# Attention softmax: dividing the first thirteen probability tiles by their row sums on ScalarE instead of VectorE, with two new semaphores

A Trainium2 kernel in raw Bass, reviewed for correctness before it was run.

## The reference

~~~python
import jax, jax.numpy as jnp
from jax import lax
import numpy as np
D_MODEL = 2048
BATCH = 1
SEQ = 256
DEPTH = 2
GRID_W = 64
CTX_LEN = 256
N_MIXERS = 2
N_HEADS = 16
N_KV_HEADS = 4
HEAD_DIM = D_MODEL // N_HEADS
KV_GROUP = N_HEADS // N_KV_HEADS
KV_DIM = N_KV_HEADS * HEAD_DIM
QKV_DIM = D_MODEL + 2 * KV_DIM
ROPE_THETA = 10000.0
Q_BLOCK = 128
N_FOURIER_GROUPS = 8
FOURIER_GROUP_DIM = D_MODEL // N_FOURIER_GROUPS
D_FF = 4 * D_MODEL
N_MOD = 6
EPS = 1e-6
N_ATTN_LAYERS = (DEPTH + N_MIXERS - 1) // N_MIXERS
N_FOURIER_LAYERS = DEPTH // N_MIXERS
kernel_name = "hybrid_gqa_fourier_dit_block"
def rms_norm(x, g):
    xf = x.astype(jnp.float32)
    y = xf * lax.rsqrt(jnp.mean(xf * xf, axis=-1, keepdims=True) + EPS)
    return (y * g.astype(jnp.float32)).astype(x.dtype)
def modulate(h, shift, scale):
    return h * (1 + scale) + shift
def axial_rope_angles(n_tokens):
    rows = n_tokens // GRID_W
    row = jnp.broadcast_to(jnp.arange(rows)[:, None], (rows, GRID_W)).reshape(-1)
    col = jnp.broadcast_to(jnp.arange(GRID_W)[None, :], (rows, GRID_W)).reshape(-1)
    n_freq = HEAD_DIM // 4
    inv_freq = ROPE_THETA ** (-jnp.arange(n_freq, dtype=jnp.float32) / n_freq)
    ang = jnp.concatenate([row.astype(jnp.float32)[:, None] * inv_freq,
                           col.astype(jnp.float32)[:, None] * inv_freq], axis=-1)
    return jnp.cos(ang), jnp.sin(ang)
def apply_rope(x, cos, sin):
    xp = x.astype(jnp.float32).reshape(x.shape[:-1] + (HEAD_DIM // 2, 2))
    x0, x1 = xp[..., 0], xp[..., 1]
    c = cos[None, :, None, :]
    s = sin[None, :, None, :]
    out = jnp.stack([x0 * c - x1 * s, x0 * s + x1 * c], axis=-1)
    return out.reshape(x.shape).astype(x.dtype)
def project_kv(h, w_kv, k_gain):
    b, n, _ = h.shape
    kv = h @ w_kv
    k, v = jnp.split(kv, 2, axis=-1)
    k = rms_norm(k.reshape(b, n, N_KV_HEADS, HEAD_DIM), k_gain)
    v = v.reshape(b, n, N_KV_HEADS, HEAD_DIM)
    return k, v
def project_qkv(h, w_qkv, q_gain, k_gain):
    b, n, _ = h.shape
    q = rms_norm((h @ w_qkv[:, :D_MODEL]).reshape(b, n, N_HEADS, HEAD_DIM), q_gain)
    k, v = project_kv(h, w_qkv[:, D_MODEL:], k_gain)
    return q, k, v
def latent_attention(q_lat, k_lat, v_lat, k_ctx, v_ctx):
    b, s = q_lat.shape[:2]
    n_blocks = s // Q_BLOCK
    qb = jnp.moveaxis(q_lat.reshape(b, n_blocks, Q_BLOCK, N_KV_HEADS, KV_GROUP, HEAD_DIM), 1, 0)
    scale = HEAD_DIM ** -0.5
    def one_block(q):
        logits = jnp.concatenate([
            jnp.einsum('bqkgd,bskd->bkgqs', q, k_lat),
            jnp.einsum('bqkgd,bskd->bkgqs', q, k_ctx)], axis=-1).astype(jnp.float32) * scale
        p = jax.nn.softmax(logits, axis=-1).astype(v_lat.dtype)
        return (jnp.einsum('bkgqs,bskd->bqkgd', p[..., :s], v_lat)
                + jnp.einsum('bkgqs,bskd->bqkgd', p[..., s:], v_ctx))
    o = lax.map(one_block, qb)
    return jnp.moveaxis(o, 0, 1).reshape(b, s, D_MODEL)
def context_attention(q_ctx, k_ctx, v_ctx):
    b, l = q_ctx.shape[:2]
    q = q_ctx.reshape(b, l, N_KV_HEADS, KV_GROUP, HEAD_DIM)
    logits = jnp.einsum('bqkgd,bskd->bkgqs', q, k_ctx).astype(jnp.float32) * (HEAD_DIM ** -0.5)
    p = jax.nn.softmax(logits, axis=-1).astype(v_ctx.dtype)
    return jnp.einsum('bkgqs,bskd->bqkgd', p, v_ctx).reshape(b, l, D_MODEL)
def fourier_mix(h, w_o):
    b, n, _ = h.shape
    hg = h.astype(jnp.float32).reshape(b, n, N_FOURIER_GROUPS, FOURIER_GROUP_DIM)
    y = jnp.fft.fftn(hg, axes=(1, 3), norm="ortho").real
    return y.reshape(b, n, D_MODEL).astype(h.dtype) @ w_o
def sq_relu_mlp(h, w1, w2):
    return jnp.square(jax.nn.relu(h @ w1)) @ w2
def setup_inputs(seed: int = 0) -> dict:
    key = jax.random.key(seed)
    ks = jax.random.split(key, 16)
    f32 = jnp.float32
    def normal(k, shape, std):
        return jax.random.normal(k, shape, f32) * std
    return {
        "x": normal(ks[0], (BATCH, SEQ, D_MODEL), 1.0),
        "c": normal(ks[1], (BATCH, D_MODEL), 1.0),
        "ctx": normal(ks[2], (BATCH, CTX_LEN, D_MODEL), 1.0),
        "c_ctx": normal(ks[3], (D_MODEL,), 1.0),
        "ada_w": normal(ks[4], (DEPTH, D_MODEL, N_MOD * D_MODEL), 0.02),
        "ada_b": normal(ks[5], (DEPTH, N_MOD * D_MODEL), 0.05),
        "norm_mix_g": 1.0 + normal(ks[6], (DEPTH, D_MODEL), 0.02),
        "norm_mlp_g": 1.0 + normal(ks[7], (DEPTH, D_MODEL), 0.02),
        "attn_w_qkv": normal(ks[8], (N_ATTN_LAYERS, D_MODEL, QKV_DIM), D_MODEL ** -0.5),
        "attn_q_norm_g": 1.0 + normal(ks[9], (N_ATTN_LAYERS, HEAD_DIM), 0.02),
        "attn_k_norm_g": 1.0 + normal(ks[10], (N_ATTN_LAYERS, HEAD_DIM), 0.02),
        "attn_w_o": normal(ks[11], (N_ATTN_LAYERS, D_MODEL, D_MODEL), D_MODEL ** -0.5),
        "fourier_w_o": normal(ks[12], (N_FOURIER_LAYERS, D_MODEL, D_MODEL), D_MODEL ** -0.5),
        "mlp_w1": normal(ks[13], (DEPTH, D_MODEL, D_FF), D_MODEL ** -0.5),
        "mlp_w2": normal(ks[14], (DEPTH, D_FF, D_MODEL), D_FF ** -0.5),
        "final_norm_g": 1.0 + normal(ks[15], (D_MODEL,), 0.02),
    }
def reference(x, c, ctx, c_ctx, ada_w, ada_b, norm_mix_g, norm_mlp_g, attn_w_qkv, attn_q_norm_g,
              attn_k_norm_g, attn_w_o, fourier_w_o, mlp_w1, mlp_w2, final_norm_g):
    cos, sin = axial_rope_angles(x.shape[1])
    silu_c = jax.nn.silu(c)
    silu_cc = jax.nn.silu(c_ctx)
    for i in range(DEPTH):
        mixer = i % N_MIXERS
        j = i // N_MIXERS
        ctx_read_later = any(l % N_MIXERS == 0 for l in range(i + 1, DEPTH))
        mod_lat = (silu_c @ ada_w[i] + ada_b[i])[:, None, :]
        sh1, sc1, g1, sh2, sc2, g2 = jnp.split(mod_lat, N_MOD, axis=-1)
        mod_ctx = silu_cc @ ada_w[i] + ada_b[i]
        csh1, csc1, cg1, csh2, csc2, cg2 = jnp.split(mod_ctx, N_MOD, axis=-1)
        h_lat = modulate(rms_norm(x, norm_mix_g[i]), sh1, sc1)
        if mixer == 0 or ctx_read_later:
            h_ctx = modulate(rms_norm(ctx, norm_mix_g[i]), csh1, csc1)
        if mixer == 0:
            q_l, k_l, v_l = project_qkv(h_lat, attn_w_qkv[j], attn_q_norm_g[j], attn_k_norm_g[j])
            q_l = apply_rope(q_l, cos, sin)
            k_l = apply_rope(k_l, cos, sin)
            if ctx_read_later:
                q_c, k_c, v_c = project_qkv(h_ctx, attn_w_qkv[j], attn_q_norm_g[j], attn_k_norm_g[j])
                o_ctx = context_attention(q_c, k_c, v_c) @ attn_w_o[j]
            else:
                k_c, v_c = project_kv(h_ctx, attn_w_qkv[j][:, D_MODEL:], attn_k_norm_g[j])
            o_lat = latent_attention(q_l, k_l, v_l, k_c, v_c) @ attn_w_o[j]
        else:
            o_lat = fourier_mix(h_lat, fourier_w_o[j])
            if ctx_read_later:
                o_ctx = fourier_mix(h_ctx, fourier_w_o[j])
        x = x + g1 * o_lat
        x = x + g2 * sq_relu_mlp(modulate(rms_norm(x, norm_mlp_g[i]), sh2, sc2), mlp_w1[i], mlp_w2[i])
        if ctx_read_later:
            ctx = ctx + cg1 * o_ctx
            ctx = ctx + cg2 * sq_relu_mlp(modulate(rms_norm(ctx, norm_mlp_g[i]), csh2, csc2),
                                          mlp_w1[i], mlp_w2[i])
    return rms_norm(x, final_norm_g)
_drawn_inputs = setup_inputs
def setup_inputs(seed=0):
    import zlib
    import numpy as np
    out = dict(_drawn_inputs(seed))
    spreads = {}
    factors = {'norm_mix_g': 8.0,
     'norm_mlp_g': 2.786,
     'attn_q_norm_g': 8.0,
     'attn_k_norm_g': 8.0,
     'final_norm_g': 2.774}
    for name, (base, spread) in spreads.items():
        noise = np.random.default_rng([zlib.crc32(name.encode()), seed]).standard_normal(out[name].shape)
        drawn = base * np.exp(spread * noise) if base else spread * noise
        out[name] = __import__('jax').numpy.asarray(drawn.astype(out[name].dtype))
    for name, factor in factors.items():
        out[name] = (out[name] * factor).astype(out[name].dtype)
    return out
~~~

## The kernel before

This version passed the check below.

Parts that the change does not touch are left out, as marked.

~~~python
from contextlib import ExitStack
import numpy as np
import concourse.bass as bass
from concourse import mybir
F32 = mybir.dt.float32
F32R = mybir.dt.float32r
ALU = mybir.AluOpType
ACT = mybir.ActivationFunctionType
AX_X = mybir.AxisListType.X
P = 128
D = 2048
KT = D // P
T = 256
HEADS, KV_HEADS, HD = 16, 4, 128
D_FF = 8192
FT = D_FF // P
GRID_W = 64
EPS = 1e-6
ROOT_D = float(D) ** 0.5
ROOT_HD = float(HD) ** 0.5
SCALE = float(HD) ** -0.5
NC = 1024
RAW = 3
SPLIT = 4
LOOKAHEAD = 4
QKV = 48
P_WO = (24, 168)
P_UP = (40, 184)
P_DOWN = (104, 248)
SUMS = [(0, 2), (0, 3), (0, 4), (1, 0), (0, 5), (1, 1), (1, 2), (1, 3), (1, 4), (1, 5)]
ROWS = {0: 0, 4: 1, 6: 2, 9: 3}
COLS = {3: 0, 5: 1, 7: 2, 8: 3}
LAID = {3: 6, 5: 7, 7: 8, 8: 9}
FOURIER_STEPS = (1, 3, 4, 6, 7, 11, 13, 15, 19, 21, 23)
UP_STEPS = {0: (3, 4, 5), 1: (9,)}
ADA_AFTER = (1, 2, 4, 5, 7, 8, 10, 11)
# ... lines 37 to 50 left out
    p = max(p for p in range(24) if products_before(p) <= r)
    return p, column_block(p), r - products_before(p)
def product_bank(r):
    return r % 6 if r < 48 else (0, 1, 3, 4, 5, 0, 1, 3, 4, 5, 0, 1, 3, 0, 1, 3)[r - 48]
def bank_before(r):
    return max(m for m in range(r) if product_bank(m) == product_bank(r))
def start_slot(n):
    return n if n < 7 else (n - 7) % 3
def vector_slot(i):
    if i < 8:
        return (7, 3)[i % 2]
    if 16 <= i < 48:
        return early_slot(i - 16)
    return i % 2
def early_slot(j):
    return (4, 5, 7, 2, 7, 2, 10, 10)[j] if j < 8 else (0, 8, 1, 9)[j % 4] if j < 16 else (8, 0, 9, 1)[j % 4]
EARLY_TENSOR = ((0, 1, 2, 3, 4, 5, 6, 7, 8, 10, 12, 14), (17, 19, 21, 23, 25, 27, 29, 31))
EARLY_VECTOR = ((9, 11, 13, 15), (16, 18, 20, 22, 24, 26, 28, 30))
def before_early(j):
    return max(p for p in range(j) if early_slot(p) == early_slot(j))
def tensor_count(j):
    return 32 + sum(p <= j for p in EARLY_TENSOR[0] + EARLY_TENSOR[1]) + (j >= KT)
def folded(v):
    return 32 + sum(len(EARLY_TENSOR[w]) + 1 for w in range(v))
def vector_halves(j):
    return 2 * sum(p <= j for p in EARLY_VECTOR[0] + EARLY_VECTOR[1])
def start_count(n):
    return sum(start_slot(m) == start_slot(n) for m in range(n + 1))
def vector_count(i):
    return sum(start_slot(m) == vector_slot(i) for m in range(32)) + sum(vector_slot(m) == vector_slot(i) for m in range(i + 1))
def summed_before(i):
    return i if i < 16 else i - 32
BLOCKED = (0, 2)
HEADS_AT = (1, 3, 7, 9, 11, 13)
ROTATE_AT = (0, 2, 5, 7, 9, 11)
SQUARES_AT = (0, 2, 3, 5)
WOVEN_SPLITS = (4, 8, 11, 12, 16, 21, 22, 25, 29, 33, 36)
WO_BANKS = (0, 1, 4, 5, 6, 7, 0, 1)
def ops_at(q):
    return tuple((j, 1) for j in range(8)) if q in BLOCKED else ((0, 2), (2, 2), (4, 2), (6, 1), (7, 1))
def ops_before(q):
    return sum(len(ops_at(p)) for p in range(q))
def full_before(q):
    return sum(4 if p in BLOCKED else 7 for p in range(q))
def row_count(v, b):
    return 4 * ROWS[v] + b + 1
def row_full(v):
    return row_count(v, 3)
V_C, V_CC, V_MIX, V_MLP = 0, 16, 32, 64
N_MISC = 96
def layer_block(nc, x, c, ctx_in, c_ctx, ada_w, ada_b, norm_mix_g, norm_mlp_g, w_qkv, q_g, k_g, w_o,
                fourier_w, w1, w2, final_g, ident_in, rope_in, dft_in, out):
    stack = ExitStack()
    base = [(nc.sbuf_base + 31) // 32 * 32]
    def place(name, shape, dt, at):
        return nc.alloc_sbuf_tensor_at(name, shape, dt, offset=at)
    def sb(name, shape, dt=F32):
        at = base[0]
        base[0] += (int(np.prod(shape[1:])) * 4 + 31) // 32 * 32
        return place(name, shape, dt, at)
    x_tm = sb("x_tm", [P, 2, D])
    hh_at = base[0]
    hh = sb("hh", [P, KT, 2, T], F32R)
    xT = place("xT", [P, KT, 2, T], F32, hh_at)[:, :, 1, :]
    h_hi, h_lo = hh[:, :, 0, :], hh[:, :, 1, :]
    shared = base[0]
    base[0] += 65536
# ... lines 118 to 169 left out
    probT = place("probT", [P, 2, 4, T], F32, shared + 24576)
    prob = place("prob", [P, 3, 2 * T], F32, shared + 32768)
    nmax = place("nmax", [P, 32, 4], F32, shared + 38912)
    sum_down = place("sum_down", [P, D], F32, shared + 36864)
    def sum_of(v):
# ... lines 175 to 191 left out
    ps = stack.enter_context(nc.psum_tensor("ps", [P, 8, 512], F32))
    def sem(name):
        return stack.enter_context(nc.semaphore(name))
    raw_in = [sem(f"raw_in{i}") for i in range(RAW)]
    ada_in = [sem(f"ada_in{i}") for i in range(11)]
    c_in = sem("c_in")
    small_in = sem("small_in")
    x_in = sem("x_in")
    ctx_rows_in = sem("ctx_rows_in")
    rope_in_sem = sem("rope_in_sem")
    dft_in_sem = sem("dft_in_sem")
    ones_set = sem("ones_set")
    silu_zero = sem("silu_zero")
    c_T = sem("c_T")
    pick_ready = sem("pick_ready")
    c_ready = sem("c_ready")
    ada_mm = sem("ada_mm")
    rows_copied = sem("rows_copied")
    col_mm = sem("col_mm")
    prod_done = sem("prod_done")
    acc_out = sem("acc_out")
    acc_add = sem("acc_add")
    xs_done = sem("xs_done")
    xss_ready = sem("xss_ready")
    xroot_ready = sem("xroot_ready")
    xn_made = sem("xn_made")
    x_T = sem("x_T")
    x_T_out = sem("x_T_out")
    ctx_T = sem("ctx_T")
    ctx_T_out = sem("ctx_T_out")
    tab_ready = sem("tab_ready")
    turn_done = sem("turn_done")
    head_sq_done = sem("head_sq_done")
    k_root = sem("k_root")
    q_root = sem("q_root")
    epi_done = sem("epi_done")
    head_T = sem("head_T")
    head_T_out = sem("head_T_out")
    col_T = sem("col_T")
    rows_T = sem("rows_T")
    early_ready = sem("early_ready")
    early_used = sem("early_used")
    row_T = sem("row_T")
    row_ready = sem("row_ready")
    bias_in = sem("bias_in")
    biased = sem("biased")
    hi_ready = sem("hi_ready")
    lo_ready = sem("lo_ready")
    slice_done = sem("slice_done")
    ada_used = sem("ada_used")
    mod_ready = sem("mod_ready")
    vec_T = sem("vec_T")
    vec_ready = sem("vec_ready")
    sig_ready = sem("sig_ready")
    silu_ready = sem("silu_ready")
    start_mods = sem("start_mods")
    a_ready = sem("a_ready")
    eps_set = sem("eps_set")
    mod_done = sem("mod_done")
    hhi_ready = sem("hhi_ready")
    h_ready = sem("h_ready")
    dve_step = sem("dve_step")
    score_ready = sem("score_ready")
    max_ready = sem("max_ready")
    exp_ready = sem("exp_ready")
    prob_ready = sem("prob_ready")
    probT_ready = sem("probT_ready")
    probT_out = sem("probT_out")
    pv_ready = sem("pv_ready")
# ... lines 261 to 422 left out
    def _(act):
        def split_hi(s):
# ... lines 425 to 435 left out
            elif s >= SPLIT:
                act.wait_ge(prod_done, products_before((s - SPLIT) // 2 + 1) if s < QKV + 2 else 64)
            act.activation(w_slot(s)[0], raw[:, piece % RAW, s % 2, :], ACT.Copy).then_inc(hi_ready, 1)
        def accumulator(cb, tt):
            return (k_acc[:, tt, :], v_acc[:, tt, :])[cb - 4] if cb >= 4 else q_acc[:, tt, 512 * cb:512 * (cb + 1)]
# ... lines 441 to 470 left out
        for i in range(8):
            act.wait_ge(x_T, i + 1)
            act.activation(xT[:, 2 * i:2 * i + 2, :], ps[:, i % 4, :].rearrange("p (a t) -> p a t", a=2),
                           ACT.Copy).then_inc(x_T_out, 1)
        def rows_out(g):
            act.wait_ge(ada_mm, 8 * g + 8)
            if g:
                act.wait_ge(col_mm, g)
            act.activation(ada_rows[:, :], ps[:, 6 + g % 2, :], ACT.Copy).then_inc(rows_copied, 1)
        def shape(g, n):
            src, dst, shift = ((xT, h_hi, mod_col), (ctxT, hc_hi, modc_col))[n]
# ... lines 482 to 484 left out
            for kt in range(4 * g, 4 * g + 4):
                act.activation(src[:, kt, :], src[:, kt, :], ACT.Identity, bias=shift[:, kt:kt + 1],
                               scale=a_col[:, n, kt:kt + 1]).then_inc(mod_done, 1)
            act.wait_ge(mod_done, 4 * (2 * g + n + 1))
            act.activation(dst[:, 4 * g:4 * g + 4, :], src[:, 4 * g:4 * g + 4, :], ACT.Copy).then_inc(hhi_ready, 1)
        def first_copy(r):
            p, cb, tt = product_at(r)
            act.wait_ge(prod_done, r + 1)
            act.activation(accumulator(cb, tt), ps[:, product_bank(r), :], ACT.Copy).then_inc(acc_out, 1)
        def head_squares(tile, src, sums):
            for h in range(4):
# ... lines 496 to 514 left out
        def heads_out(i, bank):
# ... lines 516 to 519 left out
            else:
                b, tt = (i - 4) // 2, i % 2
                dst = qT[:, 4 * b:4 * b + 4, tt * P:(tt + 1) * P]
            act.activation(dst, src, ACT.Copy).then_inc(head_T_out, 1)
        rows_out(0)
        shape(0, 0)
# ... lines 526 to 565 left out
        split_hi(47)
        act.wait_ge(ada_mm, tensor_count(1))
        heads_out(4, 6)
        q_squares(1, 0)
        q_squares(1, 1)
        q_roots(1, 1)
        heads_out(5, 7)
        def row_out(i, blocks, bank0):
            row = ada_sum if i == 6 else g_row
            for b in blocks:
                act.wait_ge(row_T, row_full(6) if i == 6 else row_count(i, b))
                act.activation(row[:, 512 * b:512 * (b + 1)], ps[:, bank0 + b, :], ACT.Copy).then_inc(row_ready, 1)
        def rows_early(v):
            act.wait_ge(ada_mm, folded(v))
            if v == 2:
                act.wait_ge(col_mm, 5)
            act.activation(ada_rows[:, :], ps[:, 2, :], ACT.Copy).then_inc(rows_copied, 1)
        for n in range(38):
            if n < 32:
                h, tt = n // 2, n % 2
                act.wait_ge(max_ready, n + 1)
                if n >= 3:
                    act.wait_ge(probT_ready, n - 2)
                act.activation(prob[:, n % 3, :], ps[:, 4 + n % 2, :], ACT.Exp, bias=nmax[:, n, 1:2],
                               scale=q_rs[:, h, tt:tt + 1], accum_out=nmax[:, n, 2:3]).then_inc(exp_ready, 1)
            if n >= 5 and n % 2 == 1 and n < 37:
                h = (n - 5) // 2
                act.wait_ge(pv_ready, h + 1)
                if h == 0:
                    act.wait_ge(ada_mm, tensor_count(5))
                if h == 12:
                    act.wait_ge(ada_mm, folded(1))
                act.activation(h_hi[:, h, :], ps[:, 7, 0:T], ACT.Copy).then_inc(o_hi_ready, 1)
            m = n - 2
            if 0 <= m < 32:
                h, tt = m // 2, m % 2
                act.wait_ge(probT_ready, m + 1)
                if h >= 2:
                    act.wait_ge(pv_ready, h - 1)
                act.activation(probT[:, h % 2, :, tt * P:(tt + 1) * P],
                               ps[:, turned_bank(m), :].rearrange("p (s q) -> p s q", s=4), ACT.Copy).then_inc(probT_out, 1)
            if n in HEADS_AT:
                heads_out(6 + HEADS_AT.index(n), 7)
            if n + 1 in WOVEN_SPLITS:
                split_hi(QKV + WOVEN_SPLITS.index(n + 1))
            if n == 22:
                rows_early(1)
            if n in (16, 18, 20, 22):
                row_out(0, ((n - 16) // 2,), 7 - (n - 16) // 2)
            if n in SQUARES_AT:
                q_squares(2 + SQUARES_AT.index(n) // 2, SQUARES_AT.index(n) % 2)
            if n == 13:
                q_roots(2, 2)
            if n == 4:
                act.wait_ge(ada_mm, tensor_count(5))
                act.dma_start(g_row[0:1, :], ada_b[0:1, 2 * D:3 * D]).then_inc(bias_in, 16)
        split_hi(59)
        def square_banks(q, j, n):
            tt, nb, bank = bank_at(q, j)
            op, base = ops_at(q).index((j, n)), ops_before(q)
            act.wait_ge(x_blk, 8 * q + j + n)
            if q in BLOCKED:
                if base + op >= 2:
                    act.wait_ge(sq_done, base + max(op - 1, 0))
                part, at = nb, 512 * (op % 2)
            else:
                act.wait_ge(sq_done, base + min(op, 3))
# ... lines 633 to 635 left out
        def root_of(q, tt):
            act.wait_ge(ss_ready, 2 * q + tt + 1)
            act.activation(rstd[:, tt, 1:2], rstd[:, tt, 0:1], ACT.Sqrt, bias=eps_col[:, 2:3],
                           scale=1.0 / D).then_inc(root_ready, 1)
        def modulate(q, i, bank, shift, gained):
            act.wait_ge(xT_ready, 8 * q + i + 1)
# ... lines 642 to 645 left out
            for k in range(2):
                kt = 2 * i + k
                act.activation(hT[:, i % 4, k, :], ps[:, bank, k * T:(k + 1) * T], ACT.Identity, bias=shift[:, kt:kt + 1],
                               scale=a_col[:, q + 2, kt:kt + 1]).then_inc(hT_ready, 1)
        def scaled(tt, blocks):
            act.wait_ge(inverted, tt + 1)
            for b in blocks:
                cols = slice(512 * b, 512 * (b + 1))
                act.activation(y_rows[:, tt, cols], y_rows[:, tt, cols], ACT.Copy, scale=rstd[:, tt, 1:2]).then_inc(fin_act, 1)
        def stage_end(q, next_first):
            if q not in BLOCKED:
# ... lines 657 to 659 left out
                if q == 1:
                    act.wait_ge(rows_T, LAID[7] - 5)
                    act.activation(ada_rows[:, :], ps[:, 7, :], ACT.Copy).then_inc(rows_copied, 1)
                if q == 3:
                    scaled(0, range(4))
                square_banks(q, 4, 2)
                square_banks(q, 6, 1)
            else:
                if q == 2:
                    act.wait_ge(rows_T, LAID[8] - 5)
                    act.activation(ada_rows[:, :], ps[:, 2, :], ACT.Copy).then_inc(rows_copied, 1)
                square_banks(q, 6, 1)
                root_of(q, 0)
# ... lines 673 to 681 left out
        for l in range(2):
            if l == 1:
# ... lines 684 to 687 left out
                for g in range(9):
                    if g < 8:
                        for nt in range(2):
                            act.wait_ge(z_mm, 2 * g + nt + 1)
                            if g >= 2:
                                act.wait_ge(y_mm, g - 1)
                            act.activation(z_hi[:, g % 2, nt], z_bank(g, nt), ACT.Copy).then_inc(zhi_ready, 1)
                    if g + 2 < 8:
                        modulate(1, g + 2, 6 + g % 2, shift, 10)
                    if g >= 1:
                        act.wait_ge(y_mm, g)
                        act.activation(h_hi[:, 2 * g - 2:2 * g, :], ps[:, 4 + (g - 1) % 2, :].rearrange("p (a t) -> p a t", a=2),
                                       ACT.Copy, scale=1.0 / T).then_inc(yhi_ready, 1)
                    if 2 <= g < 6:
                        split_hi(2 * P_WO[1] + g - 2)
# ... lines 703 to 724 left out
            def b_half(blk):
                bank0 = 4 * (blk % 2)
                rows = u[:, 4 * blk:4 * blk + 4, :]
                act.wait_ge(slice_done, 2 * P_UP[l] - QKV + 8 * (blk + 1))
                act.activation(rows, ps[:, bank0:bank0 + 4, T:2 * T], ACT.Copy).then_inc(b_out, 1)
            def relu_square(blk):
                rows = u[:, 4 * blk:4 * blk + 4, :]
# ... lines 732 to 735 left out
            for s in range(128):
# ... lines 737 to 749 left out
                if s in turns(l) and turns(l)[s] in LAID:
                    v = turns(l)[s]
                    act.wait_ge(rows_T, LAID[v] - 5)
                    act.activation(ada_rows[:, :], ps[:, 4 * ((blk + 1) % 2), :], ACT.Copy).then_inc(rows_copied, 1)
                if s in turns(l) and turns(l)[s] in ROWS:
                    row_out(turns(l)[s], range(4), 4 * ((blk + 1) % 2))
            first = 2 * P_DOWN[l]
            def u_hi(i):
# ... lines 758 to 761 left out
                slot = 2 * (i % 8)
                act.activation(h_hi[:, slot:slot + 2, :], u[:, 2 * i:2 * i + 2, :], ACT.Copy).then_inc(uhi_ready, 1)
            act.wait_ge(u_ready, 16 * l + 15)
            for i in range(3):
# ... lines 766 to 772 left out
            for s in range(124):
# ... lines 774 to 781 left out
                if l == 0 and s == 104:
                    act.wait_ge(dft_in_sem, 16)
                    act.activation(dft_hi[:, :, :], dft[:, :, :], ACT.Copy).then_inc(dft_hi_ready, 1)
                if l == 0 and s == 44:
                    act.wait_ge(ulo_ready, 8)
                    act.dma_start(late_row[0:1, :], ada_b[1:2, 2 * D:3 * D]).then_inc(bias_in, 16)
                if l == 1 and s == 80:
                    act.wait_ge(ulo_ready, 32 + 8)
                    act.dma_start(late_row[:, :], final_g.partition_broadcast(P)).then_inc(fin_in, 16)
            stage_end(2 * l + 1, None)
    @block.vector
    def _(dve):
# ... lines 794 to 838 left out
        def gain_tm(q, g0, col, v):
# ... lines 840 to 843 left out
            nc.vector.scalar_tensor_tensor(a_col[:, q + 2, :], mod_col[:, col:col + 16], 1.0, misc[:, g0:g0 + KT], ALU.add,
                                           ALU.mult).then_inc(a_ready, 1)
        steps = [0]
        def step(ins):
            ins.then_inc(dve_step, 1)
            steps[0] += 1
# ... lines 850 to 865 left out
        nc.vector.tensor_tensor(silu[:, :, 0:2], misc[:, 0:32].rearrange("p (a t) -> p t a", a=2),
                                sig[:, :].rearrange("p (a t) -> p t a", a=2), ALU.mult).then_inc(silu_ready, 1)
        def total_in(st):
            dve.wait_ge(xs_done, 4 * st + 4)
            nc.vector.tensor_reduce(rst_in[:, st, 0:1], ss_in[:, 4 * st:4 * st + 4], AX_X, ALU.add).then_inc(xss_ready, 1)
        def normed_in(st):
            src, dst = (x_tm, xn_in) if st < 2 else (c_rows, c_rows)
            dve.wait_ge(xroot_ready, st + 1)
            step(nc.vector.reciprocal(rst_in[:, st, 1:2], rst_in[:, st, 1:2]))
            for b in range(2):
                cols = slice(1024 * b, 1024 * (b + 1))
                nc.vector.tensor_scalar(dst[:, st % 2, cols], src[:, st % 2, cols], rst_in[:, st, 1:2], ROOT_D,
                                        ALU.mult, ALU.mult).then_inc(xn_made, 1)
        def take_mods(g):
            dve.wait_ge(col_mm, g + 1)
# ... lines 881 to 889 left out
            for v, dst in enumerate((mod_col, modc_col)):
                nc.vector.scalar_tensor_tensor(a_col[:, v, 4 * g:4 * g + 4], dst[:, 16 + 4 * g:20 + 4 * g], 1.0,
                                               misc[:, V_MIX + 4 * g:V_MIX + 4 * g + 4], ALU.add, ALU.mult).then_inc(a_ready, 1)
        def lower(g, n):
            src, hi, lo = ((xT, h_hi, h_lo), (ctxT, hc_hi, hc_lo))[n]
# ... lines 895 to 902 left out
        def tables():
            dve.wait_ge(rope_in_sem, 48)
            for qk in range(2):
                g = gains[:, qk:qk + 1, :]
                nc.vector.tensor_tensor(tab[:, qk, 0], rope[:, 0], g.to_broadcast([P, 2, HD]), ALU.mult).then_inc(tab_ready, 1)
                pair = g.rearrange("p a (i e) -> p a i e", e=2)
                sin = rope[:, 1].rearrange("p t (i e) -> p t i e", e=2)
                dst = tab[:, qk, 1].rearrange("p t (i e) -> p t i e", e=2)
                for e in range(2):
                    nc.vector.tensor_tensor(dst[:, :, :, e], sin[:, :, :, e], pair[:, :, :, 1 - e].to_broadcast([P, 2, HD // 2]),
                                            ALU.mult).then_inc(tab_ready, 1)
            dve.wait_ge(tab_ready, 6)
        def rotate(flat, qk, tt, slot):
# ... lines 916 to 919 left out
            for e in range(2):
                nc.vector.tensor_tensor(out[:, :, :, e], pairs[:, :, :, 1 - e], sin[:, :, :, e].to_broadcast([P, 4, HD // 2]),
                                        ALU.mult).then_inc(turn_done, 1)
            rotated[0] += 2
            dve.wait_ge(turn_done, rotated[0])
            step(nc.vector.tensor_tensor(src, src, tab[:, qk, 0, tt:tt + 1, :].to_broadcast([P, 4, HD]), ALU.mult))
            return nc.vector.tensor_tensor(flat, flat, turned[:, slot, :], ALU.add)
        rotated = [0]
        def k_epilogue(tt):
            if tt == 0:
                dve.wait_ge(k_root, 1)
                step(nc.vector.reciprocal(k_rs[:, :, :], k_rs[:, :, :]))
                step(nc.vector.tensor_scalar(k_rs[:, :, :], k_rs[:, :, :], ROOT_HD, None, ALU.mult))
            flat = k_acc[:, tt, :]
            k4 = flat.rearrange("p (h d) -> p h d", h=4)
            if tt < 2:
                step(rotate(flat, 1, tt, tt))
            else:
                step(nc.vector.tensor_tensor(k4, k4, gains[:, 1:2, :].to_broadcast([P, 4, HD]), ALU.mult))
            nc.vector.tensor_tensor(k4, k4, k_rs[:, tt, :].unsqueeze(2).to_broadcast([P, 4, HD]), ALU.mult).then_inc(epi_done, 1)
        def q_epilogue(b, tt):
            if b >= 2:
                dve.wait_ge(head_sq_done, 4 * (5 + 2 * b + tt))
            elif tt == 0:
                dve.wait_ge(q_root, b + 1)
                step(nc.vector.reciprocal(q_rs[:, 4 * b:4 * b + 4, :], q_rs[:, 4 * b:4 * b + 4, :]))
            if b or tt:
                dve.wait_ge(epi_done, 3 + 2 * b + tt)
# ... lines 948 to 1003 left out
        split_lo(47)
        def early_sum(j, half):
            slot, v = vector_slot(16 + j), j // KT
            cols = slice(1024 * half, 1024 * (half + 1))
            dst, col = (spare[7], ada_sum)[v][:, cols], silu[:, j % KT, 0:1]
            dve.wait_ge(ada_in[slot], 16 * vector_count(16 + j))
            first = j == EARLY_VECTOR[v][0]
            if first and v == 0:
                dve.wait_ge(ada_mm, tensor_count(7))
            elif first:
                dve.wait_ge(row_T, row_full(0))
            if first:
                ins = nc.vector.tensor_scalar(dst, ring(slot)[:, cols], col, None, ALU.mult)
            else:
                dve.wait_ge(early_used, vector_halves(j) - 2)
                ins = nc.vector.scalar_tensor_tensor(dst, ring(slot)[:, cols], col, dst, ALU.mult, ALU.add)
            ins.then_inc(early_used, 1)
        def take_early(v):
            dve.wait_ge(col_mm, 4 + v)
            cols = slice(48 + 16 * (v - 1), 64 + 16 * (v - 1))
            nc.vector.tensor_tensor(mod_col[:, cols].rearrange("p (j f) -> p j f", j=4),
                                    ps[:, 2, 0:16].rearrange("p (f j) -> p j f", j=4),
                                    bias_col[:, cols].rearrange("p (j f) -> p j f", j=4), ALU.add).then_inc(early_ready, 1)
        for n in range(38):
            if n < 32:
                h, tt = n // 2, n % 2
                dve.wait_ge(score_ready, n + 1)
                step(nc.vector.tensor_reduce(nmax[:, n, 0:1], ps[:, 4 + n % 2, :], AX_X, ALU.max))
                nc.vector.scalar_tensor_tensor(nmax[:, n, 1:2], nmax[:, n, 0:1], -1.0, q_rs[:, h, tt:tt + 1], ALU.mult,
                                               ALU.mult).then_inc(max_ready, 1)
            m = n - 1
            if 0 <= m < 32:
                dve.wait_ge(exp_ready, m + 1)
                step(nc.vector.reciprocal(nmax[:, m, 3:4], nmax[:, m, 2:3]))
                nc.vector.tensor_scalar(prob[:, m % 3, :], prob[:, m % 3, :], nmax[:, m, 3:4], None, ALU.mult).then_inc(prob_ready, 1)
            if n in (1, 2, 4):
                add_product(60 + (1, 2, 3)[n // 2])
            if n in WOVEN_SPLITS:
                split_lo(QKV + WOVEN_SPLITS.index(n))
            if n in ROTATE_AT:
                q_epilogue(1 + ROTATE_AT.index(n) // 2, ROTATE_AT.index(n) % 2)
            if n >= 5 and n % 2 == 1 and n < 37:
                h = (n - 5) // 2
                dve.wait_ge(o_hi_ready, h + 1)
                nc.vector.tensor_tensor(h_lo[:, h, :], ps[:, 7, 0:T], h_hi[:, h, :].bitcast(F32), ALU.subtract).then_inc(o_ready, 1)
            if n in (0, 1, 3, 6, 10):
                ada_step(0, 11 + (0, 1, 3, 6, 10).index(n))
            if n == 15:
                dve.wait_ge(q_root, 3)
                step(nc.vector.reciprocal(q_rs[:, 8:16, :], q_rs[:, 8:16, :]))
            if n == 14:
                add_bias(0, g_row)
            if n == 24:
                take_early(1)
            if 13 <= n < 21 or 23 <= n < 37:
                early_sum((9 if n < 21 else 6) + (n - 13) // 2 * 2, (n - 13) % 2)
        split_lo(59)
        def gate_banks(q, j, n):
            tt, nb, bank = bank_at(q, j)
            cols = slice(512 * nb, 512 * (nb + n))
            last, op = j + n - 1, ops_at(q).index((j, n))
            if q in BLOCKED and tt == 0:
                dve.wait_ge(bank_full, full_before(q) + j // 2 + 1)
            elif q in BLOCKED:
                dve.wait_ge(slice_done, 2 * P_WO[q // 2] - QKV + 8 * (j // 2 + 1))
            elif last < 7:
                dve.wait_ge(bank_full, full_before(q) + last + 1)
            else:
# ... lines 1072 to 1075 left out
            nc.vector.tensor_tensor(buf.rearrange("p (a t) -> p a t", a=n), ps[:, bank:bank + n, :],
                                    (ada_sum if q == 2 else g_row)[:, cols].rearrange("p (a t) -> p a t", a=n), ALU.mult).then_inc(gated_ready, 1)
            dve.wait_ge(gated_ready, ops_before(q) + op + 1)
            nc.vector.tensor_tensor(x_tm[:, tt, cols], x_tm[:, tt, cols], buf, ALU.add).then_inc(x_blk, n)
# ... lines 1080 to 1083 left out
        def invert(q, tt):
            dve.wait_ge(root_ready, 2 * q + tt + 1)
            ins = nc.vector.reciprocal(rstd[:, tt, 1:2], rstd[:, tt, 1:2])
            if q == 3:
                ins.then_inc(inverted, 1)
                dve.wait_ge(inverted, tt + 1)
            else:
                step(ins)
        def normed(q, tt, b):
            cols = slice(512 * b, 512 * (b + 1))
            nc.vector.tensor_scalar(xn[:, tt, cols], x_tm[:, tt, cols], rstd[:, tt, 1:2], None, ALU.mult).then_inc(xn_ready, 1)
        def h_split(q, i):
            c0 = 8 * q + i
# ... lines 1097 to 1099 left out
            nc.vector.tensor_tensor(h_lo[:, 2 * i:2 * i + 2, :], hT[:, i % 4], h_hi[:, 2 * i:2 * i + 2, :].bitcast(F32),
                                    ALU.subtract).then_inc(hl_ready, 1)
        def stage_end(q, next_first, middle=None):
            if q in BLOCKED:
                gate_banks(q, 6, 1)
# ... lines 1105 to 1145 left out
            else:
                dve.wait_ge(weighted, 5)
                for b in range(2):
                    cols = slice(512 * b, 512 * (b + 1))
                    nc.vector.tensor_scalar(y_rows[:, 1, cols], y_rows[:, 1, cols], rstd[:, 1, 1:2], None,
                                            ALU.mult).then_inc(fin_dve, 1)
        def weigh(tt, b, n):
            cols = slice(512 * b, 512 * (b + n))
            if (tt, b) == (0, 0):
                dve.wait_ge(fin_in, 16)
            dve.wait_ge(x_blk, 8 * 3 + 4 * tt + b + n)
            nc.vector.tensor_tensor(y_rows[:, tt, cols], x_tm[:, tt, cols], late_row[:, cols], ALU.mult).then_inc(weighted, 1)
        for l in range(2):
            if l == 1:
                h_split(1, 0)
                h_split(1, 1)
                for g in range(9):
# ... lines 1163 to 1169 left out
                    if g >= 1:
                        dve.wait_ge(yhi_ready, g)
                        nc.vector.scalar_tensor_tensor(h_lo[:, 2 * g - 2:2 * g, :],
                                                       ps[:, 4 + (g - 1) % 2, :].rearrange("p (a t) -> p a t", a=2), 1.0 / T,
                                                       h_hi[:, 2 * g - 2:2 * g, :].bitcast(F32),
                                                       ALU.mult, ALU.subtract).then_inc(y_ready, 1)
                    if 2 <= g < 6:
                        split_lo(2 * P_WO[1] + g - 2)
# ... lines 1178 to 1202 left out
            def scales():
                take_col(v, 2)
                gain_tm(2, V_MLP + KT, 160, 8)
            stage_end(q, 2 * P_UP[l], scales if l else None)
            first = 2 * P_UP[l]
            h_split(q, 0)
# ... lines 1209 to 1263 left out
    def _(pe):
# ... lines 1265 to 1417 left out
        def rows_last(first, tt, nb):
# ... lines 1419 to 1422 left out
            ins.then_inc(*((slice_done, 4) if tt == 1 and nb == 3 else (bank_full, 1)))
        def turn_x(q, tt, i, bank, wait_bank=None):
            pe.wait_ge(xn_ready, 8 * min(q, 2) + 4 * tt + i // 2 + 1)
            for k in range(2):
# ... lines 1427 to 1508 left out
                pe.wait_ge(head_T_out, 6 + n // 4)
            if n < 2:
                pe.wait_ge(acc_add, 41 + n)
            else:
                pe.wait_ge(exp_ready, n - 1)
            mm(ps[:, 4 + n % 2, :], qT[:, h, tt * P:(tt + 1) * P], kT[:, h // 4, :], start=True, stop=True).then_inc(score_ready, 1)
        score(0)
        for n in range(38):
            if n + 1 < 32:
                score(n + 1)
            if n in (0, 1, 3):
                product(61 + (n + 1) // 2)
            if n >= 6:
                if n == 6:
                    pe.wait_ge(acc_add, 48)
                if n % 2 == 0:
                    pe.wait_ge(o_ready, (n - 6) // 2 + 1)
                block_unit(0, n % 2, (n - 6) // 2)
            if n == 2:
                early_piece(4)
                early_piece(5)
            if n in (6, 9):
                early_piece(4 + n // 3)
            if n in (11, 13, 15, 17):
                early_piece(n - 3)
            if n == 21:
                early_fold(1)
            if n == 23:
                early_cols(1)
            if n >= 25 and n % 2:
                early_piece(n - 8)
            m = n - 1
            if 0 <= m < 32:
                pe.wait_ge(prob_ready, m + 1)
                if m >= 5:
                    pe.wait_ge(probT_out, m - 1)
                elif m >= 1:
                    pe.wait_ge(probT_out, m)
                else:
                    pe.wait_ge(head_T_out, 5)
                for st in range(4):
                    ins = nc.tensor.transpose(ps[:, turned_bank(m), st * P:(st + 1) * P], prob[:, m % 3, st * P:(st + 1) * P], ident[:, :])
                ins.then_inc(probT_ready, 1)
            if n in (15, 17, 19, 21):
                if n == 15:
                    pe.wait_ge(biased, 1)
                pe.wait_ge(o_ready, (n - 3) // 2)
                turn_row(0, ((n - 15) // 2,), 7 - (n - 15) // 2)
            if n >= 4 and n % 2 == 0 and n < 36:
                h = (n - 4) // 2
                if n in (16, 18, 20, 22):
                    pe.wait_ge(row_ready, row_count(0, (n - 16) // 2))
                pe.wait_ge(probT_out, 2 * h + 2)
                if h:
                    pe.wait_ge(o_ready, h)
                if n <= 14:
                    pe.wait_ge(head_T_out, 6 + sum(a < n for a in HEADS_AT))
                for st in range(4):
                    ins = mm(ps[:, 7, 0:T], v_acc[:, st, (h // 4) * HD:(h // 4 + 1) * HD], probT[:, h % 2, st, :], start=(st == 0),
                             stop=(st == 3))
                ins.then_inc(pv_ready, 1)
            if n in HEADS_AT:
                pe.wait_ge(head_T_out, 6 + HEADS_AT.index(n))
                if n >= 5:
                    pe.wait_ge(o_ready, (n - 3) // 2)
                turn_heads(6 + HEADS_AT.index(n), 7)
        for l in range(2):
# ... lines 1576 to 1665 left out
            for blk in range(16):
# ... lines 1667 to 1673 left out
                for p in range(8):
# ... lines 1675 to 1679 left out
                    t = turns(l).get(8 * blk + p)
                    if t is not None:
                        pe.wait_ge(ab_ready, 16 * l + blk)
                        if t in ROWS:
# ... lines 1684 to 1686 left out
                    t = picks(l).get(8 * blk + p)
                    if t is not None:
                        pick_cols(t, 4 * ((blk + 1) % 2))
                if l == 0 and blk in (5, 15):
# ... lines 1691 to 1708 left out
def constants():
# ... lines 1710 to 1713 left out
    row, col = (tok // GRID_W).astype(np.float32), (tok % GRID_W).astype(np.float32)
    ang = np.concatenate([row[:, None] * inv, col[:, None] * inv], axis=1)
    ang = np.repeat(ang, 2, axis=1).astype(np.float64)
    sign = np.where(np.arange(HD) % 2, 1.0, -1.0)[None, :]
    rope = np.stack([np.cos(ang), sign * np.sin(ang)]).astype(np.float32)
    k = np.outer(np.arange(T), np.arange(T)) % T
# ... lines 1720 to 1722 left out
_INS = ["x", "c", "ctx", "c_ctx", "ada_w", "ada_b", "norm_mix_g", "norm_mlp_g", "attn_w_qkv", "attn_q_norm_g",
        "attn_k_norm_g", "attn_w_o", "fourier_w_o", "mlp_w1", "mlp_w2", "final_norm_g"]
def kernel(**inputs):
# ... lines 1726 to 1731 left out
    for name in _INS:
# ... lines 1733 to 1738 left out
        args.append(nc.dram_tensor(f"in_{name}", a.shape, _mybir.dt.from_np(a.dtype), kind="ExternalInput").ap())
    for name, a in zip(("ident", "rope", "dft"), constants()):
        arrays[f"const_{name}"] = a
        args.append(nc.dram_tensor(f"const_{name}", a.shape, _mybir.dt.from_np(a.dtype), kind="ExternalInput").ap())
    args.append(nc.dram_tensor("out_0", (1, T, D), _mybir.dt.float32, kind="ExternalOutput").ap())
# ... lines 1744 to 1747 left out
~~~

## The change

In the attention loop VectorE normalises each probability tile while it also carries weight splits, rotary epilogues and modulation sums. For the first `SCALED = 13` tiles VectorE now computes only the reciprocal of the row sum. ScalarE then multiplies the tile in place with a Copy activation whose scale is that reciprocal. The new semaphores `inverse_ready` and `scaled_ready` carry the hand-over, and the remaining nineteen tiles keep the VectorE path under `prob_ready`.

~~~diff
--- before.py
+++ after.py
@@ -80,8 +80,9 @@
     return sum(start_slot(m) == vector_slot(i) for m in range(32)) + sum(vector_slot(m) == vector_slot(i) for m in range(i + 1))
 def summed_before(i):
     return i if i < 16 else i - 32
 BLOCKED = (0, 2)
+SCALED = 13
 HEADS_AT = (1, 3, 7, 9, 11, 13)
 ROTATE_AT = (0, 2, 5, 7, 9, 11)
 SQUARES_AT = (0, 2, 3, 5)
 WOVEN_SPLITS = (4, 8, 11, 12, 16, 21, 22, 25, 29, 33, 36)
@@ -223,8 +224,10 @@
     turn_done = sem("turn_done")
     head_sq_done = sem("head_sq_done")
     k_root = sem("k_root")
     q_root = sem("q_root")
+    inverse_ready = sem("inverse_ready")
+    scaled_ready = sem("scaled_ready")
     epi_done = sem("epi_done")
     head_T = sem("head_T")
     head_T_out = sem("head_T_out")
     col_T = sem("col_T")
@@ -595,8 +598,12 @@
                     act.wait_ge(ada_mm, tensor_count(5))
                 if h == 12:
                     act.wait_ge(ada_mm, folded(1))
                 act.activation(h_hi[:, h, :], ps[:, 7, 0:T], ACT.Copy).then_inc(o_hi_ready, 1)
+            if 1 <= n <= SCALED:
+                act.wait_ge(inverse_ready, n)
+                act.activation(prob[:, (n - 1) % 3, :], prob[:, (n - 1) % 3, :], ACT.Copy,
+                               scale=nmax[:, n - 1, 3:4]).then_inc(scaled_ready, 1)
             m = n - 2
             if 0 <= m < 32:
                 h, tt = m // 2, m % 2
                 act.wait_ge(probT_ready, m + 1)
@@ -1033,10 +1040,13 @@
                                                ALU.mult).then_inc(max_ready, 1)
             m = n - 1
             if 0 <= m < 32:
                 dve.wait_ge(exp_ready, m + 1)
-                step(nc.vector.reciprocal(nmax[:, m, 3:4], nmax[:, m, 2:3]))
-                nc.vector.tensor_scalar(prob[:, m % 3, :], prob[:, m % 3, :], nmax[:, m, 3:4], None, ALU.mult).then_inc(prob_ready, 1)
+                if m < SCALED:
+                    nc.vector.reciprocal(nmax[:, m, 3:4], nmax[:, m, 2:3]).then_inc(inverse_ready, 1)
+                else:
+                    step(nc.vector.reciprocal(nmax[:, m, 3:4], nmax[:, m, 2:3]))
+                    nc.vector.tensor_scalar(prob[:, m % 3, :], prob[:, m % 3, :], nmax[:, m, 3:4], None, ALU.mult).then_inc(prob_ready, 1)
             if n in (1, 2, 4):
                 add_product(60 + (1, 2, 3)[n // 2])
             if n in WOVEN_SPLITS:
                 split_lo(QKV + WOVEN_SPLITS.index(n))
@@ -1538,9 +1548,12 @@
             if n >= 25 and n % 2:
                 early_piece(n - 8)
             m = n - 1
             if 0 <= m < 32:
-                pe.wait_ge(prob_ready, m + 1)
+                if m < SCALED:
+                    pe.wait_ge(scaled_ready, m + 1)
+                else:
+                    pe.wait_ge(prob_ready, m + 1 - SCALED)
                 if m >= 5:
                     pe.wait_ge(probT_out, m - 1)
                 elif m >= 1:
                     pe.wait_ge(probT_out, m)
~~~

## The check

The check is the build for the chip, then a run in the instruction-level simulator with its race detector on. The run must end, and the outputs must be finite and agree with the reference within bounds. The ways it can end:

A. it passes
B. a data race: two accesses to the same memory (SBUF, PSUM or DRAM) that nothing orders, a PSUM bank conflict among them
C. a semaphore race: a wait that different increments can meet, or an increment or clear that is not ordered with a wait and can change what the wait sees
D. deadlock or hang: instructions wait on each other for ever, whether the build finds the cycle, the simulator stops, or the run times out
E. NaN or inf turns up in an output or on the way
F. wrong values: finite, but they differ from the reference by more than the check allows
G. a read of memory that was never written or still holds another tile's data, or an access out of bounds
H. the build refuses the kernel: no space, an operand or instruction that the hardware rules do not allow, or a check of the builder such as low-precision accumulation
I. the chip stops the program with an error

## The review, before the run

**Counts.** VectorE takes the new branch for m = 0..12 and increments `inverse_ready` 13 times. ScalarE runs `if 1 <= n <= SCALED` for n = 1..13, waits for n and scales tile n-1, which is the same 13 tiles. TensorE waits `scaled_ready, m + 1` for m = 0..12. From m = 13 it waits `prob_ready, m + 1 - SCALED`, which is 1 at m = 13 and 19 at m = 31, and VectorE gives exactly 19 increments. Each new semaphore has one producing engine and rises in program order. No other wait on `prob_ready` is visible.

**`prob` on one engine.** ScalarE reads in place what its own Exp wrote one trip earlier. Program order alone is weak here, but the chain closes. Exp n-1 raises `exp_ready` to n, VectorE waits `exp_ready, m + 1` = n before the reciprocal, and ScalarE waits `inverse_ready, n`. That chain covers both the tile and the `nmax[:, n - 1, 3:4]` operand.

**Reuse of the three slots.** Exp n overwrites slot n % 3 after `act.wait_ge(probT_ready, n - 2)`, so tile n-3 has been transposed. That transpose waited for the tile's scaling, so the scaling write, the TensorE read and the next Exp are ordered. At the switch, Exp 13 writes slot 1, VectorE scales it at n = 14, and ScalarE no longer touches it.

**The dropped `step`.** The reciprocal for m < 13 is no longer awaited on VectorE. No VectorE instruction reads column 3 for those tiles. The only instruction between the awaited `tensor_reduce` and the reciprocal is the one writing `nmax[:, n, 1:2]`, which ScalarE reads. The reduce of each trip is still a `step`, so anything relying on completion of the previous trip keeps it. `steps[0]` is counted as the code is generated, so the count stays consistent. `sum_down` overlaps `prob` and `nmax`, but ScalarE's last scaling precedes Exp 14, whose `exp_ready` VectorE awaits at n = 15.

**Order lost on TensorE.** The old wait implied VectorE had reached trip n. `scaled_ready` n implies `inverse_ready` n, which is the same trip. The new wait is therefore at least as strong for the PSUM banks.

**Deadlock.** This is the place deserving the least trust, because TensorE's transpose in trip n now waits for ScalarE's trip n.
- ScalarE n needs `max_ready` n+1, which comes from score n, issued in TensorE trip n-1.
- It needs `probT_ready` n-2, from TensorE trip n-2.
- For odd n >= 5 it first waits `pv_ready` (n-5)//2 + 1. For n = 13 that is 5, raised by TensorE at h = 4, trip 12.
- At n = 5 it waits `tensor_count(5)`, whose last pieces TensorE issues at n = 2.
- The tail of ScalarE trip n-1 holds `heads_out`, which needs `turn_heads` at the end of TensorE trip n-1.
- That tail also holds woven splits. Split 48 at trip 3 needs only products issued before the transposes. Splits 50 and 51, at trips 10 and 11, need all 64, and product 63 is issued at n = 3.
- For m = 1..4 TensorE also waits `probT_out, m`, raised in ScalarE trip n after the scaling, from a transpose of TensorE trip n-1.
- `inverse_ready` n sits just behind `max_ready` n+1 in VectorE's trip, and its `exp_ready` n comes from ScalarE trip n-1.

Every edge goes back a trip or to earlier code in the same trip, so there is no cycle.

**Hardware rules and numerics.** A Copy activation with a [P, 1] fp32 scale, in place, already appears in `scaled` with `rstd[:, tt, 1:2]`. The Trainium skill page on ScalarE activations gives `func(scale * in + bias)` in fp32, with pointer scales allowed and Copy present in every table set. The product is the fp32 multiplication VectorE did. Reciprocals are of positive row sums, as before. Shapes are [128, 512] in and out.

**Resources.** No SBUF or PSUM is added. The two semaphores join a large but apparently modest set. The hidden sync block is the residual doubt.

Chances: A 93%, B 2%, C 1%, D 2%, E 0.3%, F 0.7%, G 0.3%, H 0.5%, I 0.2%.
Forecast: A

## The result

The version passed the check. It also gave the right result on a Trainium2 chip.

## An earlier try

An earlier version of this change failed with a semaphore race:

~~~text
SemaphoreRace: PE (I-8902) waits for semaphore $175 prob_ready >= 13, which can be met by Activation (I-1712) (incremented it to 13) and also by DVE (I-4769) (incremented it to 14): on hardware the wait may pass after either.
~~~

From that version to this one:

~~~diff
--- before.py
+++ after.py
@@ -220,18 +220,19 @@
     x_T_out = sem("x_T_out")
     ctx_T = sem("ctx_T")
     ctx_T_out = sem("ctx_T_out")
     tab_ready = sem("tab_ready")
     turn_done = sem("turn_done")
     head_sq_done = sem("head_sq_done")
     k_root = sem("k_root")
     q_root = sem("q_root")
     inverse_ready = sem("inverse_ready")
+    scaled_ready = sem("scaled_ready")
     epi_done = sem("epi_done")
     head_T = sem("head_T")
     head_T_out = sem("head_T_out")
     col_T = sem("col_T")
     rows_T = sem("rows_T")
     early_ready = sem("early_ready")
     early_used = sem("early_used")
     row_T = sem("row_T")
     row_ready = sem("row_ready")
@@ -595,19 +596,19 @@
                 act.wait_ge(pv_ready, h + 1)
                 if h == 0:
                     act.wait_ge(ada_mm, tensor_count(5))
                 if h == 12:
                     act.wait_ge(ada_mm, folded(1))
                 act.activation(h_hi[:, h, :], ps[:, 7, 0:T], ACT.Copy).then_inc(o_hi_ready, 1)
             if 1 <= n <= SCALED:
                 act.wait_ge(inverse_ready, n)
                 act.activation(prob[:, (n - 1) % 3, :], prob[:, (n - 1) % 3, :], ACT.Copy,
-                               scale=nmax[:, n - 1, 3:4]).then_inc(prob_ready, 1)
+                               scale=nmax[:, n - 1, 3:4]).then_inc(scaled_ready, 1)
             m = n - 2
             if 0 <= m < 32:
                 h, tt = m // 2, m % 2
                 act.wait_ge(probT_ready, m + 1)
                 if h >= 2:
                     act.wait_ge(pv_ready, h - 1)
                 act.activation(probT[:, h % 2, :, tt * P:(tt + 1) * P],
                                ps[:, turned_bank(m), :].rearrange("p (s q) -> p s q", s=4), ACT.Copy).then_inc(probT_out, 1)
             if n in HEADS_AT:
@@ -1542,19 +1543,22 @@
                 early_piece(n - 3)
             if n == 21:
                 early_fold(1)
             if n == 23:
                 early_cols(1)
             if n >= 25 and n % 2:
                 early_piece(n - 8)
             m = n - 1
             if 0 <= m < 32:
-                pe.wait_ge(prob_ready, m + 1)
+                if m < SCALED:
+                    pe.wait_ge(scaled_ready, m + 1)
+                else:
+                    pe.wait_ge(prob_ready, m + 1 - SCALED)
                 if m >= 5:
                     pe.wait_ge(probT_out, m - 1)
                 elif m >= 1:
                     pe.wait_ge(probT_out, m)
                 else:
                     pe.wait_ge(head_T_out, 5)
                 for st in range(4):
                     ins = nc.tensor.transpose(ps[:, turned_bank(m), st * P:(st + 1) * P], prob[:, m % 3, st * P:(st + 1) * P], ident[:, :])
                 ins.then_inc(probT_ready, 1)
~~~

## Which parts matter

Each of these was run through the same check:

- the change without its part at lines 1037 to 1038 (from `step(nc.vector.reciprocal(nmax[:, m, 3:4], nmax[:, m, 2:3]))`) of the kernel before: deadlocked ("DeadlockException: Deadlock detected! / simulate(): machine quiescent with 15 timeline(s) still parked — deadlock: /   core 0 I-1562: parked on SemWait { wait: SyncWait { sync_type: semaphore, id: 144, ant_name: Some("inverse_ready"), wait_mode: sem_ge_imm, wait_value: Some(1), wait_reg: None }, receive_overhead_ns: 8 }")
- the change without its part at lines 1542 to 1542 (from `pe.wait_ge(prob_ready, m + 1)`) of the kernel before: deadlocked ("DeadlockException: Deadlock detected! / simulate(): machine quiescent with 13 timeline(s) still parked — deadlock: /   core 0 I-1564: parked on SemWait { wait: SyncWait { sync_type: semaphore, id: 147, ant_name: Some("head_T"), wait_mode: sem_ge_imm, wait_value: Some(7), wait_reg: None }, receive_overhead_ns: 8 }")

## Why

The change moves 13 of the 32 tile scalings to ScalarE. The main question is how TensorE learns that a tile is finished, and the earlier try answers it.

**One semaphore, two producers.** The earlier try had ScalarE increment `prob_ready` for tiles 0 to 12 and VectorE increment it for tiles 13 to 31. TensorE's `m + 1` is 13 at m = 12. The tool reported that this wait "can be met by Activation (I-1712) (incremented it to 13) and also by DVE (I-4769) (incremented it to 14)".

The code shows why the two are unordered. In ScalarE's trip 13, Exp 13 comes before the scaling of tile 12. VectorE's trip 14 waits `exp_ready, m + 1` with m = 13, so to normalise tile 13 it needs Exp 13 but not the scaling of tile 12. Twelve ScalarE increments plus that one also make 13. TensorE could then transpose tile 12 before its division by the row sum.

The passing version gives each engine its own count. TensorE waits `pe.wait_ge(scaled_ready, m + 1)` for 1 to 13, and `pe.wait_ge(prob_ready, m + 1 - SCALED)` for 1 to 19. VectorE raises `prob_ready` exactly 19 times.

**The hand-over.** ScalarE scales in place a tile that its own Exp wrote. The chain is: Exp raises `exp_ready`, VectorE waits for it and takes the reciprocal, which raises `inverse_ready`, and ScalarE runs `act.wait_ge(inverse_ready, n)`. This orders both the tile and the scale column `nmax[:, n - 1, 3:4]`. The Trainium skill's page "VectorE: DVE Perf Modes" reports stale same-engine reads without a semaphore, including a ScalarE accumulator output used as the next operation's scale. Program order alone would therefore be a weak argument. Dropping the `inverse_ready` wait would leave the scale read unordered against VectorE's write (not run).

**The run without the VectorE part.** VectorE keeps its old two lines, so nothing raises `inverse_ready`. In code order, ScalarE's first wait on it is at n = 1, ahead of the first scaling. The run stopped with that wait parked at value 1.

**The run without the TensorE part.** TensorE's trip 1 waits `prob_ready` for 1 (m = 0), then transposes, and reaches `turn_heads(6, 7)` at the end of the trip. ScalarE's trip 1 scales tile 0 and then reaches `heads_out(6, 7)`. VectorE's first `prob_ready` increment comes only at n = 14, behind `score_ready` 15, which TensorE supplies in a later trip. TensorE waits for VectorE, VectorE waits for scores, and ScalarE waits for the head transposes. The printed timeline, parked on `head_T` at 7, fits ScalarE at `heads_out(6, 7)`. The message names no engine, and the wait line itself is left out above.

**Slots.** Exp n waits `act.wait_ge(probT_ready, n - 2)`, so tile n-3 has been transposed before its slot is written again. That transpose had waited for the tile's scaling.

**Another slip.** Writing `m + 1` on the second branch would ask for 14 at m = 13, when VectorE can give at most two increments before it needs TensorE to go on. That would hang (not run).

**Not settled.** No run shows whether the move saves time. The values 13 for `SCALED` and 3 for the slots were not varied.

## On a chip

The pass shows order and values in the simulator, and the result states that the version also gave the right result on a Trainium2 chip. Speed on the chip, and how many runs stand behind that result, are open; nothing shown bears on either.

## The review in hindsight

The forecast was right. The deciding step was "Each new semaphore has one producing engine and rises in program order", together with "VectorE gives exactly 19 increments". A single producer is what `prob_ready` lacked in the earlier try.

The review stopped at the property and did not say what it prevents. Exp 13 comes ahead of the scaling of tile 12 in ScalarE's trip 13, so VectorE's tile 13 can finish before ScalarE's tile 12, and a shared count could not tell them apart. The review had both facts in reach in its paragraph on the switch.

The hand-over paragraph was sound: it did not rely on ScalarE's program order and closed the chain through `exp_ready` and `inverse_ready`. The deadlock section's finding of no cycle agrees with the pass; the two runs with a part left out deadlocked because a wait's increment was missing or came too late.

One weak sentence is "The two semaphores join a large but apparently modest set", which contradicts itself and gives no count. The Trainium skill's overview page gives 256 hardware semaphores per NeuronCore, of which some are reserved.

## What to carry to other kernels

When part of a loop's work moves to another engine, check every semaphore the old engine raised for that work. If both engines would now raise the same one, and a wait asks for a count that increments of either can meet, look for an order between the last increment of one and the first of the other; without it, add that order, or give each engine its own semaphore and rebase the waits. Then check that producer, hand-over and consumer changed together, because here leaving out either the VectorE or the TensorE part ended in deadlock.
